# A change to a kernel

A Trainium2 kernel in Tile. Each change is traced through the code before it is run; then its result is given, and at the end why.

## The inputs

From the reference program:

~~~python
D_MODEL = 1024
BATCH = 1
SEQ = 256
DEPTH = 2
N_A = DEPTH // 2
N_B = DEPTH - N_A
D_FF = 2816
LRU_WIDTH = D_MODEL
LRU_BLOCKS = 4
LRU_BW = LRU_WIDTH // LRU_BLOCKS
CONV_W = 4
LRU_C = 8.0
N_HEADS = 16
HEAD_DIM = 64
D_ATTN = N_HEADS * HEAD_DIM
Q_BLOCK = 128
EPS = 1e-6
GRID_W = 64
CTX_LEN = 256
FOUR_GROUPS = 4
FOUR_GC = D_MODEL // 8
FOUR_WIDTH = FOUR_GROUPS * FOUR_GC
NA_HEADS = 8
NA_HEAD_DIM = D_MODEL // 16
NA_WIDTH = NA_HEADS * NA_HEAD_DIM
NA_WIN_ROWS = 8
NA_WIN_COLS = 16
POOL_SIZES = (2, 4, 8, 16)
POOL_GC = D_MODEL // len(POOL_SIZES)
MLP_HIDDEN = 4 * D_MODEL
N_MOD = 6
RMS_EPS = 1e-6
N_EVEN = (DEPTH + 1) // 2
N_ODD = DEPTH // 2
_drawn_inputs = setup_inputs
def setup_inputs(seed=0):
    out = dict(first_inputs(seed))
    for name, value in second_inputs(seed + 1).items():
        if name != "x":
            out[name + "_2"] = value
    return out
def setup_inputs(seed=0):
    import zlib
    import numpy as np
    out = dict(_drawn_inputs(seed))
    spreads = {}
    factors = {'ffn1_norm': 8.0,
     'mix_norm': 4.568,
     'a_b_r': 8.0,
     'a_b_i': 8.0,
     'kv_norm': 5.112,
     'k_norm': 8.0,
     'q_norm': 8.0,
     'ffn2_norm': 8.0,
     'norm1_g_2': 7.466,
     'norm2_g_2': 14.7,
     'q_norm_g_2': 24.853,
     'k_norm_g_2': 8.0,
     'rpb_2': 64.0,
     'pool_scale_2': 28.168}
    for name, (base, spread) in spreads.items():
        noise = np.random.default_rng([zlib.crc32(name.encode()), seed]).standard_normal(out[name].shape)
        drawn = base * np.exp(spread * noise) if base else spread * noise
        out[name] = __import__('jax').numpy.asarray(drawn.astype(out[name].dtype))
    for name, factor in factors.items():
        out[name] = (out[name] * factor).astype(out[name].dtype)
    return out
~~~

## The kernel

This version passes the check below. Parts that the changes do not touch are left out, as marked.

~~~python
from contextlib import ExitStack
import numpy as np
import concourse.bass as bass
import concourse.tile as tile
from concourse import mybir
F32 = mybir.dt.float32
F32R = mybir.dt.float32r
AF = mybir.ActivationFunctionType
ALU = mybir.AluOpType
AX = mybir.AxisListType
P = 128
S = 256
D = 1024
DFF = 2816
HID = 4096
EPS = 1e-6
BIG = 1e30
FLUSH_AT = 4
FLUSH_T = 6
TAIL = 1
AHEAD = 600
ACT, ACC = 38, 1
LS, LN = (2, 3), (2, 3)
PIN_E, PIN_M = -2, -2
PIECE = 1024
EVEN_LOAD, EVEN_PART = (6, 2), (9, 2)
STICK_LOAD, STICK_PART, STICK_Q = (8, 3), (13, 1), 2
def _chunks(n):
    out = []
    c = 0
    while c < n:
        w = min(512, n - c)
        out.append((c, w))
        c += w
    return out
def _groups(rows, w):
    kt, per = rows // P, 2048 // w
    return [(k, min(per, kt - k)) for k in range(0, kt, per)]
def _pack_tile(w, k0, nk, c0, wd):
    return w[k0 * P : (k0 + nk) * P, c0 : c0 + wd].reshape(nk, P, wd).transpose(1, 0, 2).reshape(P, nk * wd)
def _plan(rows, cols):
    off, plan = 0, []
    for c0, wd in _chunks(cols):
        parts = []
        for k0, nk in _groups(rows, wd):
            parts.append((k0, nk, off))
            off += P * nk * wd
        plan.append((c0, wd, parts))
    return plan, off
def _pack(w):
    plan, total = _plan(*w.shape)
    out = np.empty(total, w.dtype)
    for c0, wd, parts in plan:
        for k0, nk, off in parts:
            out[off : off + P * nk * wd] = _pack_tile(w, k0, nk, c0, wd).reshape(-1)
    return out
def _col(v):
    return np.asarray(v).reshape(-1, P).T
def _turned(x):
    return np.ascontiguousarray(x.T.reshape(4, 2, P, S).transpose(0, 2, 1, 3).reshape(4 * P, 2 * S))
_WEIGHTS = {}
# ... lines 62 to 75 left out
_VECS = {}
def _vec_table():
    names = []
    for l in range(2):
        names += [(f"ffn1_norm{l}", 8), (f"mix_norm{l}", 8), (f"ffn2_norm{l}", 8), (f"norm1{l}", 8), (f"norm2{l}", 8)]
        names += [(f"b_mod{l}", 48)]
    names += [("kv_norm", 8), ("conv_w", 32), ("conv_b", 8), ("b_r", 8), ("b_i", 8), ("lam", 8)]
    names += [("pool_scale", 8), ("k_norm", 1), ("q_norm", 1), ("k_norm2", 1), ("q_norm2", 1)]
    off = 0
    for n, w in names:
        _VECS[n] = (off, w)
        off += w
    return off
_NV = _vec_table()
def _layout(inputs):
# ... lines 91 to 101 left out
    def put(name, cols):
        o, w = _VECS[name]
        vec[:, o : o + w] = cols
# ... lines 105 to 118 left out
    for name, src in (("k_norm", "k_norm"), ("q_norm", "q_norm"), ("k_norm2", "k_norm_g_2"), ("q_norm2", "q_norm_g_2")):
        v = g[src].reshape(-1)
        put(name, np.concatenate([v, v]).reshape(P, 1))
    a["vec"] = vec
    for name, src in (("wr", "a_w_r"), ("wi", "a_w_i")):
        a[name] = np.ascontiguousarray(g[src][0].reshape(4, 2, P, 256).transpose(2, 0, 1, 3).reshape(P, 2048))
    a["wpool"] = np.ascontiguousarray(g["w_pool_2"][0].reshape(4, 2, P, 256).transpose(2, 0, 1, 3).reshape(P, 2048))
    rpb = g["rpb_2"][0]
    q = np.arange(64)
# ... lines 128 to 130 left out
    dc = np.clip(k[None, :] - q[:, None] + 15, 0, 30)
    bias = np.empty((2, 64, 8, 6, 64), np.float32)
    for rp in range(2):
        for s in range(6):
            bias[rp, :, :, s, :] = np.where(inside[:, None, :], rpb[:, 5 + s - rp, :][:, dc].transpose(1, 0, 2), -BIG)
    bias = bias.reshape(P, 2, 4, 384)
    a["rpb"] = np.concatenate([bias[:, :, :2], np.zeros((P, 2, 1, 384), np.float32), bias[:, :, 2:]], axis=2).reshape(P, 2 * 5 * 384)
    i = np.arange(P)
    ident = np.eye(P, dtype=np.float32)
    flip = ident[::-1]
    stick = np.zeros((P, 3, P), np.float32)
    hidden = np.where(i[:, None] + i[None, :] <= 127, -BIG, 0.0)
    stick[:, 0, :] = hidden
    stick[:, 2, :] = hidden
    n = np.arange(S)
    ang = 2.0 * np.pi * (np.outer(n, n) % S) / S
    fn = np.concatenate([np.cos(ang), np.sin(ang)], axis=1) / np.sqrt(S * P)
    fn = fn.reshape(2, P, 2 * S).transpose(1, 0, 2).reshape(P, 4 * S)
    angc = 2.0 * np.pi * (np.outer(i, i) % P) / P
    fc = np.concatenate([np.cos(angc), -np.sin(angc)], axis=1)
    pool = np.zeros((4, S, S))
    for gi, w in enumerate((2, 4, 8, 16)):
        lo, hi = np.clip(n - w // 2, 0, S), np.clip(n + w - w // 2, 0, S)
        for t in range(S):
            pool[gi, lo[t] : hi[t], t] = 1.0 / (hi[t] - lo[t])
            pool[gi, t, t] -= 1.0
    pool = pool.reshape(4, 2, P, S).transpose(2, 0, 1, 3).reshape(P, 8 * S)
    a["con"] = np.concatenate([ident, flip, stick.reshape(P, 3 * P)], axis=1).astype(np.float32)
    a["dft"] = np.concatenate([fn.astype(np.float32), g["w_four_2"][0].transpose(1, 0, 2).reshape(P, 512), fc.astype(np.float32)], axis=1)
    a["pool"] = pool.astype(np.float32)
    return a
def v2(t):
    return t.rearrange("p (b n) -> p b n", b=2)
class _Kernel:
    def __init__(self, ctx, tc, dram, out, stop=None):
        self.tc, self.nc, self.dram, self.out, self.stop = tc, tc.nc, dram, out, stop
        pool = lambda name, bufs, **k: ctx.enter_context(tc.tile_pool(name=name, bufs=bufs, **k))
        self.const = pool("const", 1)
        self.raw_p = pool("raw", 4)
        self.hi_p = pool("hi", 4)
# ... lines 171 to 173 left out
        self.junk_p = pool("junk", 1)
        self.sm_p = pool("sm", 6)
        self.ps = pool("ps", 6, space=bass.MemoryType.PSUM)
        self.pt = pool("pt", 2, space=bass.MemoryType.PSUM)
        self.background = []
        self.deferred = []
        self.marks = []
    def vec(self, name, k=0, n=None):
        o, w = _VECS[name]
        return self.vecs[:, o + k : o + (w if n is None else k + n)]
    def slot(self, name, dtype=F32, shape=(P, 512)):
        return self.act_p.tile(list(shape), dtype, tag="a", name=name)
    def pair(self):
        return self.slot("ah", F32R), self.slot("al", F32R)
    def behind(self, ins):
        return self.tc.issue_after(ins.ins)
    def ahead(self):
        return self.tc.high_priority(AHEAD)
    def next_chunk(self, name, i):
        return self.chunk(name, i, self.marks[-2:-1])
    def bank(self, name="mm"):
        return self.ps.tile([P, 512], F32, tag="mm", name=name)
    def tbank(self, name="tr"):
        return self.pt.tile([P, 512], F32, tag="tr", name=name)
    def split(self, src, hi, lo, engine=None):
        nc = self.nc
        nc.scalar.activation(out=hi, in_=src, func=AF.Copy)
        (engine or nc.vector).tensor_tensor(out=lo, in0=src, in1=hi.bitcast(F32), op=ALU.subtract)
    def raw(self, name, off, n):
        t = self.raw_p.tile([P, 2048], F32, tag="raw", name="raw")
        self.nc.sync.dma_start(t[:, :n], self.dram[name][off : off + P * n].rearrange("(p n) -> p n", p=P))
        return t
    def wsplit(self, t, n):
        hi = self.hi_p.tile([P, 2048], F32R, tag="hi", name="hi")
        lo = self.lo_p.tile([P, 2048], F32R, tag="lo", name="lo")
        for i in range(0, n, PIECE):
            sl = slice(i, min(n, i + PIECE))
            self.split(t[:, sl], hi[:, sl], lo[:, sl])
        return hi, lo
# ... lines 213 to 226 left out
    def chunk(self, name, i, pins=(), rider=None):
        _, rows, cols = _WEIGHTS[name][1:]
        plan, _ = _plan(rows, cols)
        _, wd, parts = plan[i]
        return wd, self.parts(name, parts, wd, pins, rider)
    def shifted_chunk(self, name, i, sh):
        acc = self.acc_p.tile([P, 512], F32, tag="acc", name="acc")
        def rider(k, w):
            with self.ahead():
                self.scaled_sum(acc, w, sh[:, k : k + 1], k == 0)
        return self.chunk(name, i, rider=rider), acc
    def scaled_sum(self, acc, w, s, first):
        if first:
            self.nc.vector.tensor_scalar(out=acc, in0=w, scalar1=s, scalar2=None, op0=ALU.mult)
        else:
            self.nc.vector.scalar_tensor_tensor(out=acc, in0=w, scalar=s, in1=acc, op0=ALU.mult, op1=ALU.add)
    def chunk_ff(self, name, part, c, pins=()):
        base = part * P * (D // P) * DFF
        c0, wd = _chunks(DFF)[c]
        parts = [(k0, nk, base + P * (D // P) * c0 + P * k0 * wd) for k0, nk in _groups(D, wd)]
        return wd, self.parts(name, parts, wd, pins)
    def mm_token(self, ps, a, t, w, first, last):
        nc = self.nc
        k, wh, wl = w
        ah, al = a[k // 2]
        o = (k % 2) * S + t * P
        ah, al = ah[:, o : o + P], al[:, o : o + P]
        nc.tensor.matmul(ps, lhsT=ah, rhs=wh, start=first, stop=False)
        nc.tensor.matmul(ps, lhsT=ah, rhs=wl, start=False, stop=False)
        nc.tensor.matmul(ps, lhsT=al, rhs=wh, start=False, stop=last)
    def mm_turned(self, ps, a, b, w, first, last):
        nc = self.nc
        k, wh, wl = w
        ah, al = a[k // 2]
        o = (k % 2) * S
        ah, al = ah[:, o : o + S], al[:, o : o + S]
        wh, wl = wh[:, b * P : (b + 1) * P], wl[:, b * P : (b + 1) * P]
        ps = ps[:, (b % 2) * S : (b % 2 + 1) * S]
        mm = lambda lhsT, rhs, start, stop: nc.tensor.matmul(ps, lhsT=lhsT, rhs=rhs, start=start, stop=stop, skip_group_check=True)
        mm(wh, ah, first, False)
        mm(wh, al, False, False)
        mm(wl, ah, False, last)
    def defer(self, fn):
        self.deferred.append(fn)
    def flush(self, n=None):
        todo, self.deferred = self.deferred[:n], self.deferred[len(self.deferred[:n]):]
        for fn in todo:
            fn()
    def stages(self, n, *fns, fill=None):
        fill = fill or {}
        for i in range(n + max(lag for _, lag in fns)):
            if i:
                self.flush()
            for fn, lag in reversed(fns):
                if 0 <= i - lag < n:
                    fn(i - lag)
            for fn in fill.get(i, ()):
                fn()
    def unit(self, a, t, chunk, name="mm"):
        wd, ws = chunk
        ps = self.bank(name)
        n = len(self.deferred)
        for i, w in enumerate(ws):
            if i == min(FLUSH_AT, len(ws) - 1):
                self.flush(n)
            self.mm_token(ps[:, :wd], a, t, w, i == 0, i == len(ws) - 1)
        return ps
    def lead_units(self, a, chunk, name="mm"):
        wd, ws = chunk
        ps = [self.bank(name), self.bank(name)]
        for k2 in range(len(ws) // 2):
            if k2 >= 2:
                self.flush()
            for t in range(2):
                for w in ws[2 * k2 : 2 * k2 + 2]:
                    self.mm_token(ps[t][:, :wd], a, t, w, w[0] == 0, w[0] == len(ws) - 1)
        return ps
    def turned(self, a, chunk, done, name="mm", lead=False):
        wd, ws = chunk
        nb = wd // S
# ... lines 307 to 327 left out
    def transpose4(self, src, n=4):
        ps = self.tbank()
        for j in range(n):
            self.nc.tensor.transpose(ps[:, j * P : (j + 1) * P], src[:, j * P : (j + 1) * P], self.ident)
        return ps
    def split_tr(self, src, dst, half, t):
        ps = self.transpose4(src)
        for j in range(2):
            if t == 0:
                dst[2 * half + j] = self.pair()
            tr = ps[:, j * S : (j + 1) * S].rearrange("p (b n) -> p b n", b=2)
            hi, lo = (v2(z)[:, :, t * P : (t + 1) * P] for z in dst[2 * half + j])
            self.split(tr, hi, lo)
    def squares(self, k2, src):
        sq = self.slot("sq")
        self.nc.scalar.activation(out=sq, in_=src, func=AF.Square)
        if k2 == 0:
            self.acc_sq = sq
        else:
            self.nc.gpsimd.tensor_tensor(out=self.acc_sq, in0=self.acc_sq, in1=sq, op=ALU.add)
    def fold(self, sq):
        self.nc.gpsimd.tensor_tensor(out=sq[:, 0:S], in0=sq[:, 0:S], in1=sq[:, S : 2 * S], op=ALU.add)
        return sq[:, 0:S]
    def rstd(self, parts, tag="rs"):
        nc = self.nc
        ps = self.tbank()
# ... lines 354 to 358 left out
        ms = self.sm_p.tile([P, 2], F32, tag="ms", name="ms")
        rs = self.sm_p.tile([P, 2], F32, tag=tag, name="rs")
# ... lines 361 to 366 left out
    def spread(self, diag):
        ps = self.tbank()
        self.nc.tensor.matmul(ps[:, 0:S], lhsT=self.ones, rhs=diag[:, 0:S], start=True, stop=True)
        return ps[:, 0:S]
    def later_norm(self, parts, want, done):
        def one():
            with self.ahead():
                rs, diag = self.rstd(parts)
            if not want:
                done(rs, None)
                return
            def two():
                r = self.slot("R")
                with self.ahead():
                    self.nc.scalar.activation(out=r[:, 0:S], in_=self.spread(diag), func=AF.Copy)
                    done(rs, r[:, 0:S])
            self.defer(two)
        self.defer(one)
    def gained(self, src, k2, gain, turn=False):
        nc = self.nc
        hi, lo = self.pair()
        for b in range(2):
            g = gain[:, 2 * k2 + b : 2 * k2 + b + 1]
            sl = slice(b * S, (b + 1) * S)
            s = src[:, sl][:, ::-1] if turn else src[:, sl]
            nc.scalar.activation(out=hi[:, sl], in_=s, func=AF.Copy, scale=g)
            nc.vector.scalar_tensor_tensor(
                out=lo[:, sl], in0=s, scalar=g, in1=hi[:, sl].bitcast(F32), op0=ALU.mult, op1=ALU.subtract
            )
        return hi, lo
    def set_norm(self, rs, r):
        self.rs, self.R = rs, r
    def prep(self, gain, k2, xT, want=True):
        xT[k2] = self.gained(self.x[k2], k2, self.vec(gain))
        self.squares(k2, self.x[k2])
        if k2 == 3:
            self.later_norm([self.fold(self.acc_sq)], want, self.set_norm)
    def load(self):
        nc = self.nc
        con = self.const.tile([P, 5 * P], F32, name="con")
        self.x = [self.const.tile([P, 512], F32, name=f"x{k}") for k in range(4)]
        self.vecs = self.const.tile([P, _NV], F32, name="vecs")
        nc.scalar.dma_start(self.vecs, self.dram["vec"])
        for k in range(4):
            nc.sync.dma_start(self.x[k], self.dram["x"][k * P : (k + 1) * P])
        nc.scalar.dma_start(con, self.dram["con"])
        self.mhalf = self.const.tile([P, 16], F32, name="mhalf")
        nc.gpsimd.memset(self.mhalf, -0.5)
        self.ones = self.const.tile([P, P], F32, name="ones")
        nc.gpsimd.memset(self.ones, 1.0)
        self.ident = con[:, 0:P]
        self.flip = con[:, P : 2 * P]
        self.stick_mask = con[:, 2 * P : 5 * P].rearrange("p (b n) -> p b n", b=3)
    def tick(self):
        if self.background:
            self.background.pop(0)()
    def residual(self, k2, ps, scale):
        nc = self.nc
        x = self.x[k2]
        if isinstance(scale, float):
            nc.vector.scalar_tensor_tensor(out=x, in0=ps, scalar=scale, in1=x, op0=ALU.mult, op1=ALU.add)
            return
        for b in range(2):
            sl = slice(b * S, (b + 1) * S)
            nc.vector.scalar_tensor_tensor(
                out=x[:, sl], in0=ps[:, sl], scalar=scale[:, 2 * k2 + b : 2 * k2 + b + 1], in1=x[:, sl], op0=ALU.mult, op1=ALU.add
            )
    def by_token(self, out, ps, op=ALU.mult):
        self.nc.vector.tensor_tensor(out=v2(out), in0=v2(ps), in1=self.R.unsqueeze(1).to_broadcast([P, 2, S]), op=op)
    def ffn(self, a_name, b_name, xT, after, before=None, inject=None, first=False):
        nc = self.nc
        nch = len(_chunks(DFF))
        hT, s_ = [None] * (DFF // S), {}
        def gate_done(c, j, ps):
            s = s_[j] = self.slot("s")
            self.by_token(s, ps)
            nc.scalar.activation(out=s, in_=s, func=AF.Silu)
            nc.gpsimd.tensor_tensor(out=v2(s), in0=v2(s), in1=self.R.unsqueeze(1).to_broadcast([P, 2, S]), op=ALU.mult)
        def up_done(c, j, ps):
            s = s_.pop(j)
            nc.vector.tensor_tensor(out=s, in0=ps, in1=s, op=ALU.mult)
            hi, lo = hT[2 * c + j] = self.pair()
            self.split(s, hi, lo)
# ... lines 450 to 463 left out
        self.gemm2(b_name, hT, 0.5, after)
    def gemm2(self, name, aT, scale, after):
        _, rows, cols = _WEIGHTS[name][1:]
        plan, _ = _plan(rows, cols)
        np_ = len(plan[0][2])
        marks = self.marks[-2:]
        lead = np_ - min(TAIL, np_)
        order = [(i, j) for i in range(lead) for j in range(2)] + [(i, j) for j in range(2) for i in range(lead, np_)]
        step = 0
        for h in range(2):
            _, wd, parts = plan[h]
            banks, tiles = [None, None], {}
            for i, j in order:
# ... lines 477 to 488 left out
                if i == np_ - 1:
                    self.residual(2 * h + j, banks[j], scale)
                    after(2 * h + j)
    def gemm2_parts(self, name, aT, scale, after):
        _, rows, cols = _WEIGHTS[name][1:]
        plan, _ = _plan(rows, cols)
        tiles = {}
        def load(h, i, pins=()):
            _, wd, parts = plan[h]
            tiles[h, i] = self.parts(name, parts[i : i + 1], wd, pins)
        def part(h, i, j):
            n = len(self.deferred)
            ps = self.bank("o")
            if (h, i) not in tiles:
                load(h, i)
            ws = tiles[h, i]
            for b in range(2):
                for w in ws:
                    self.mm_turned(ps, aT, 2 * j + b, w, w is ws[0], w is ws[-1])
            self.flush(n)
            self.residual(2 * h + j, ps, scale)
            if i == len(plan[h][2]) - 1:
                after(2 * h + j)
        return load, part
    def decay_rate(self):
        nc = self.nc
        t = lambda n: self.const.tile([P, 8], F32, name=n)
        lam = self.vec("lam")
        neg, ab, q, den, z, z2, acc = (t(f"lam{i}") for i in range(7))
        self.rate4, self.rate8 = t("rate4"), t("rate8")
        nc.gpsimd.tensor_scalar(out=neg, in0=lam, scalar1=-1.0, scalar2=None, op0=ALU.mult)
        nc.vector.tensor_tensor(out=ab, in0=neg, in1=lam, op=ALU.max)
        nc.scalar.activation(out=q, in_=ab, func=AF.Sigmoid, scale=-1.0)
        nc.gpsimd.tensor_scalar(out=den, in0=q, scalar1=-1.0, scalar2=2.0, op0=ALU.mult, op1=ALU.add)
        nc.vector.reciprocal(out=den, in_=den)
        nc.gpsimd.tensor_tensor(out=z, in0=q, in1=den, op=ALU.mult)
        nc.gpsimd.tensor_tensor(out=z2, in0=z, in1=z, op=ALU.mult)
        nc.gpsimd.memset(acc, 2.0 / 19)
        for n in range(8, -1, -1):
            nc.gpsimd.tensor_tensor(out=acc, in0=acc, in1=z2, op=ALU.mult)
            nc.gpsimd.tensor_scalar(out=acc, in0=acc, scalar1=2.0 / (2 * n + 1), scalar2=None, op0=ALU.add)
        nc.gpsimd.tensor_tensor(out=acc, in0=acc, in1=z, op=ALU.mult)
        nc.gpsimd.tensor_scalar(out=neg, in0=neg, scalar1=0.0, scalar2=None, op0=ALU.max)
        nc.gpsimd.tensor_tensor(out=acc, in0=acc, in1=neg, op=ALU.add)
        nc.gpsimd.tensor_scalar(out=self.rate4, in0=acc, scalar1=4.0, scalar2=None, op0=ALU.mult)
        nc.gpsimd.tensor_scalar(out=self.rate8, in0=acc, scalar1=-8.0, scalar2=None, op0=ALU.mult)
    def const_raw(self, name, n, width):
        per = 2048 // width
        out = []
        for i in range(0, n, per):
            m = min(per, n - i)
            t = self.raw_p.tile([P, 2048], F32, tag="raw", name=name)
            self.nc.sync.dma_start(t[:, : m * width], self.dram[name][:, i * width : (i + m) * width])
            out += [t[:, j * width : (j + 1) * width] for j in range(m)]
        return out
    def rglru(self, xT, after):
# ... lines 545 to 567 left out
        def gate_done(c, j, ps):
            self.by_token(gT[2 * c + j], ps)
# ... lines 570 to 612 left out
        def gated():
            self.flush()
            with self.behind(i3):
                for b in range(4):
                    nc.scalar.activation(out=gT[b], in_=gT[b], func=AF.Gelu_apprx_tanh)
            for b in range(4):
                y = self.slot("y")
                nc.gpsimd.tensor_tensor(out=y, in0=gT[b], in1=rec[b], op=ALU.mult)
                aT[b] = self.pair()
                self.split(y, *aT[b])
        self.context_gemm(gated)
        self.gemm2("wout", aT, 1.0, after)
    def head_scale(self, ps, rs, r):
        nc = self.nc
        sq = self.slot("sq")
        mark = nc.scalar.activation(out=sq, in_=ps, func=AF.Square, scale=1.0 if rs is None else rs)
        nc.vector.tensor_reduce(out=r, in_=sq.rearrange("p (h d) -> p h d", h=8), axis=AX.X, op=ALU.add)
        nc.gpsimd.tensor_scalar(out=r, in0=r, scalar1=1.0 / 64, scalar2=EPS, op0=ALU.mult, op1=ALU.add)
        nc.gpsimd.tensor_tensor(out=r, in0=r, in1=self.mhalf[:, 0:8], op=ALU.pow)
        if rs is not None:
            nc.gpsimd.tensor_scalar(out=r, in0=r, scalar1=rs, scalar2=None, op0=ALU.mult)
        return mark
    def heads_out(self, n, gain, dst, t, soon=False):
        def later():
            tr = self.transpose4(n)
            for j in range(2):
                self.nc.scalar.activation(
                    out=dst[j].rearrange("p (c n) -> p c n", c=2)[:, :, t * P : (t + 1) * P],
                    in_=tr[:, j * 256 : (j + 1) * 256].rearrange("p (c n) -> p c n", c=2), func=AF.Copy, scale=gain,
                )
        if soon:
            self.defer(later)
        else:
            self.defer(lambda: self.defer(later))
    def head_norm(self, ps, rs, gain, dst, t):
        r = self.sm_p.tile([P, 8], F32, tag="hr", name="hr")
        mark = self.head_scale(ps, rs, r)
        n = self.slot("n")
        self.nc.vector.tensor_tensor(
            out=n.rearrange("p (h d) -> p h d", h=8), in0=ps.rearrange("p (h d) -> p h d", h=8),
            in1=r.unsqueeze(2).to_broadcast([P, 8, 64]), op=ALU.mult,
        )
        self.heads_out(n, gain, dst, t)
        return mark
    def head_raw(self, ps, rs, gain, dst, t, r):
        n = self.slot("n")
        self.nc.scalar.activation(out=n, in_=ps, func=AF.Copy)
        self.heads_out(n, gain, dst, t, True)
        return self.head_scale(ps, rs, r)
    def kv_prep(self):
        self.kv_aT = [self.gained(self.x[k2], k2, self.vec("kv_norm"), True) for k2 in range(4)]
        rs = self.rs
        def turn():
            ps = self.tbank()
            self.nc.tensor.matmul(ps[:, 0:2], lhsT=self.flip, rhs=rs, start=True, stop=True)
            self.kv_rs = self.sm_p.tile([P, 2], F32, tag="rsr", name="rsr", bufs=1)
            self.nc.vector.tensor_copy(out=self.kv_rs, in_=ps[:, 0:2])
        self.defer(turn)
    def kv_gemm(self):
# ... lines 672 to 674 left out
        for c in range(4):
            ch = self.chunk("kv", c)
            for r in range(2):
                rs = self.kv_rs[:, 1 - r : 2 - r]
                ps = self.unit(self.kv_aT, r, ch)
                if c < 2:
                    self.head_norm(ps, rs, self.vec("k_norm"), self.kT[2 * c : 2 * c + 2], r)
                else:
                    nc.scalar.activation(out=self.v[r][c - 2], in_=ps, func=AF.Copy, scale=rs)
    def stick(self, xT, after):
        nc = self.nc
        qT = [self.slot("qT") for _ in range(4)]
        qr, pin = {}, [None, None]
        def q_done(c, t, ps):
            qr[c, t] = self.sm_p.tile([P, 8], F32, tag=f"qr{c}{t}", name="qr", bufs=1)
            self.marks.append(self.head_raw(ps, self.rs[:, t : t + 1], self.qgain, qT[2 * c : 2 * c + 2], t, qr[c, t]))
        for t, ps in enumerate(self.lead_units(xT, self.chunk("wq", 0))):
            q_done(0, t, ps)
        wq = self.chunk("wq", 1)
        q_unit = lambda t: q_done(1, t, self.unit(xT, t, wq))
        q_unit(0)
        aT = [None] * 4
        o, zm, p_, wt = {}, {}, {}, {}
        flat = lambda a: a.rearrange("p b n -> p (b n)")
        def scores(h):
            pair, base = h // 2, 64 * (h % 2)
            rows = slice(base, base + 64)
            q = qT[pair // 2][rows, (pair % 2) * S : (pair % 2 + 1) * S]
            k = self.kT[pair // 2][rows, (pair % 2) * S : (pair % 2 + 1) * S]
            z = self.bank("z")
            nc.tensor.matmul(z[:, 0:256], lhsT=q[:, P:S], rhs=k, start=True, stop=True)
            nc.tensor.matmul(z[:, 256:384], lhsT=q[:, 0:P], rhs=k[:, P:S], start=True, stop=True)
            zm = self.zm[h % len(self.zm)]
            for t, b0, b1 in ((1, 0, 2), (0, 2, 3)):
                pin[0] = nc.vector.scalar_tensor_tensor(
                    out=zm[:, b0:b1, 1:129], in0=z[:, b0 * P : b1 * P].rearrange("p (b n) -> p b n", b=b1 - b0),
                    scalar=qr[h // 8, t][:, h % 8 : h % 8 + 1], in1=self.stick_mask[:, b0:b1], op0=ALU.mult, op1=ALU.add,
                )
            p, sg = self.slot("p", F32, (P, 3, 129)), self.slot("sg", F32, (P, 3, P))
            nc.scalar.activation(out=p, in_=zm, func=AF.Sigmoid, scale=-1.0)
            pin[1] = nc.scalar.activation(out=sg, in_=zm[:, :, 1:129], func=AF.Sigmoid)
            nc.vector.tensor_tensor_scan(
                out=flat(p), data0=flat(p), data1=flat(self.first_one), initial=0.0, op0=ALU.mult, op1=ALU.add
            )
            nc.gpsimd.tensor_tensor(out=sg, in0=sg, in1=p[:, :, 0:128], op=ALU.mult)
            p_[h] = flat(sg)
        def turn(h):
            tr = self.transpose4(p_.pop(h), 3)
            wt[h] = self.slot("wT", F32, (P, 384))
            if h % 2:
                nc.scalar.activation(out=wt[h], in_=tr[:, 0:384], func=AF.Copy)
            else:
                nc.vector.tensor_copy(out=wt[h], in_=tr[:, 0:384])
        def weigh(h):
            half, hh = divmod(h, 8)
            if hh == 0:
                o[half] = [self.bank("o"), self.bank("o")]
            wT = wt.pop(h)
            v = [self.v[r][half][:, hh * 64 : (hh + 1) * 64] for r in range(2)]
            od = [o[half][t][:, hh * 64 : (hh + 1) * 64] for t in range(2)]
            nc.tensor.matmul(od[1], lhsT=wT[:, 0:P], rhs=v[0], start=True, stop=False)
            nc.tensor.matmul(od[1], lhsT=wT[:, P : 2 * P], rhs=v[1], start=False, stop=True)
            nc.tensor.matmul(od[0], lhsT=wT[:, 2 * P : 3 * P], rhs=v[1], start=True, stop=True)
            if hh == 7:
                for t in range(2):
                    s = self.slot("s")
                    nc.scalar.activation(out=s, in_=o[half][t], func=AF.Copy)
                    self.defer(lambda t=t, s=s: self.split_tr(s, aT, half, t))
        load, part = self.gemm2_parts("wo", aT, 1.0, after)
        fill = {STICK_Q: [lambda: q_unit(1)]}
        for n in range(2):
            fill.setdefault(STICK_LOAD[0] + STICK_LOAD[1] * n, []).append(lambda n=n: load(n, 0, list(pin)))
            for j in range(2):
                fill.setdefault(STICK_PART[0] + STICK_PART[1] * (2 * n + j), []).append(lambda n=n, j=j: part(n, 0, j))
        self.stages(16, (scores, 0), (turn, LS[0]), (weigh, LS[1]), fill=fill)
        self.flush()
        for h in range(2):
            for j in range(2):
                part(h, 1, j)
    def mod_pieces(self, l):
        nc = self.nc
        pieces = []
        def piece(n):
            w = self.raw(f"mod{l}", n * P * 2 * D, 2 * D)
            for s, cols in [(self.silu_c, self.mod[l])] + ([(self.silu_x, self.modx)] if l == 0 and n < 8 else []):
                for b in range(2):
                    junk = self.junk_p.tile([P, D], F32, tag="junk", name="junk")
                    nc.vector.tensor_tensor_reduce(
                        out=junk, in0=w[:, b * D : (b + 1) * D], in1=s, scale=1.0, scalar=0.0, op0=ALU.mult, op1=ALU.add,
                        accum_out=cols[:, 2 * n + b : 2 * n + b + 1],
                    )
        for n in range(24):
            pieces.append(lambda n=n: piece(n))
            if l == 0 and n == 7:
                pieces += [lambda: (self.ctx_gain(), self.context_prep()), self.context_turn]
        pieces.append(lambda: self.mod_done(l))
        return pieces
    def ctx_gain(self):
        self.nc.gpsimd.tensor_tensor(out=self.modx, in0=self.modx, in1=self.vec("b_mod0", 0, 16), op=ALU.add)
        self.nc.gpsimd.tensor_scalar(out=self.Gx, in0=self.modx[:, 8:16], scalar1=1.0, scalar2=None, op0=ALU.add)
        self.nc.gpsimd.tensor_tensor(out=self.Gx, in0=self.Gx, in1=self.vec("norm10"), op=ALU.mult)
    def mod_done(self, l):
        nc = self.nc
        m = self.mod[l]
        nc.gpsimd.tensor_tensor(out=m, in0=m, in1=self.vec(f"b_mod{l}"), op=ALU.add)
        for i in range(2):
            g = self.G[l][i]
            nc.gpsimd.tensor_scalar(out=g, in0=m[:, 24 * i + 8 : 24 * i + 16], scalar1=1.0, scalar2=None, op0=ALU.add)
            nc.gpsimd.tensor_tensor(out=g, in0=g, in1=self.vec(f"norm{i + 1}{l}"), op=ALU.mult)
        if l:
            nc.gpsimd.tensor_tensor(out=m[:, 16:24], in0=m[:, 16:24], in1=self.vec("pool_scale"), op=ALU.mult)
    def modulated(self, n, k2, G, sh):
        nc = self.nc
        hi, lo = self.pair()
        v = self.slot("v")
        for b in range(2):
            sl, k = slice(b * S, (b + 1) * S), slice(2 * k2 + b, 2 * k2 + b + 1)
            self.last = nc.scalar.activation(out=hi[:, sl], in_=n[:, sl], func=AF.Identity, scale=G[:, k], bias=sh[:, k])
            nc.vector.tensor_scalar(out=v[:, sl], in0=n[:, sl], scalar1=G[:, k], scalar2=sh[:, k], op0=ALU.mult, op1=ALU.add)
        nc.vector.tensor_tensor(out=lo, in0=v, in1=hi.bitcast(F32), op=ALU.subtract)
        return hi, lo
    def prep_mod(self, l, which, k2, ops):
# ... lines 797 to 805 left out
        nc.scalar.activation(out=sq, in_=self.x[3], func=AF.Square)
        def done(rs, r):
            self.set_norm(rs, r)
            for k in range(4):
                n = self.slot("n")
                nc.gpsimd.tensor_tensor(out=v2(n), in0=v2(self.x[k]), in1=r.unsqueeze(1).to_broadcast([P, 2, S]), op=ALU.mult)
                ops[1][k] = self.modulated(n, k, G, sh)
                self.marks.append(self.last)
        self.later_norm([self.sq3, sq[:, 0:S], sq[:, S : 2 * S]], True, done)
    def mlp(self, l, ops, after):
# ... lines 816 to 818 left out
        def done(c, j, ps):
            r = self.slot("r")
            nc.scalar.activation(out=r, in_=ps, func=AF.Relu)
            nc.vector.tensor_tensor(out=r, in0=ps, in1=r, op=ALU.mult)
            hT[2 * c + j] = self.pair()
            self.split(r, *hT[2 * c + j])
        def first_done(j, ps):
            s, r = self.slot("s"), self.slot("r")
            self.by_token(s, ps)
            for b in range(2):
                sl, col = slice(b * S, (b + 1) * S), shw[:, 2 * j + b : 2 * j + b + 1]
                nc.scalar.activation(out=r[:, sl], in_=s[:, sl], func=AF.Relu, bias=col)
                nc.vector.scalar_tensor_tensor(out=r[:, sl], in0=s[:, sl], scalar=col, in1=r[:, sl], op0=ALU.add, op1=ALU.mult)
            hT[j] = self.pair()
            self.split(r, *hT[j])
        ch, acc = self.shifted_chunk(a, 0, self.mod[l][:, 24:32])
        shw = self.sm_p.tile([P, 4], F32, tag="shw", name="shw", bufs=1)
# ... lines 836 to 850 left out
    def context_prep(self):
        nc = self.nc
        src = [self.slot("ctx") for _ in range(4)]
        for k in range(4):
            nc.sync.dma_start(src[k], self.dram["ctx"][k * P : (k + 1) * P])
            self.squares(k, src[k])
        self.ctx_n = src
        def done(rs, r):
            for n in src:
                nc.gpsimd.tensor_tensor(out=v2(n), in0=v2(n), in1=r.unsqueeze(1).to_broadcast([P, 2, S]), op=ALU.mult)
        self.later_norm([self.fold(self.acc_sq)], True, done)
    def context_turn(self):
        self.ctx_aT = [self.modulated(n, k, self.Gx, self.modx[:, 0:8]) for k, n in enumerate(self.ctx_n)]
# ... lines 864 to 878 left out
    def even(self, ops, after):
        nc = self.nc
        f = [None, None]
        qT = [self.slot("q2") for _ in range(2)]
        kT = [self.slot("k2") for _ in range(2)]
        v = [self.slot("v2") for _ in range(2)]
        def evac(c, t, ps):
            if c == 0:
                nc.scalar.activation(out=f[t], in_=ps, func=AF.Copy)
            elif c == 1:
                self.head_norm(ps, None, self.qgain2, qT, t)
            elif c == 2:
                self.head_norm(ps, None, self.vec("k_norm2"), kT, t)
            else:
                nc.scalar.activation(out=v[t], in_=ps, func=AF.Copy)
        ch, acc = self.shifted_chunk("wie", 1, self.mod[0][:, 0:8])
        shw = self.slot("shw")
        def shift():
            ps = self.tbank()
            nc.tensor.matmul(ps, lhsT=self.ones, rhs=acc, start=True, stop=True)
            nc.scalar.activation(out=shw, in_=ps, func=AF.Copy)
        self.defer(shift)
        for t, ps in enumerate(self.lead_units(ops[0], ch)):
# ... lines 902 to 906 left out
        for t, ps in enumerate(self.lead_units(xT, ch)):
# ... lines 908 to 914 left out
        fn = [four[:, 0:512], four[:, 512:1024]]
        wf, fc = four[:, 1024:1536], four[:, 1536:1792]
        aT = [None] * 4
        o, l, pp, pt, pin = [None, None], [None, None], {}, {}, [None, None]
        def scores(i):
            t, h = divmod(i, 8)
            if h == 0:
                l[t] = self.sm_p.tile([P, 8], F32, tag=f"l{t}", name="l", bufs=1)
            pair, base = h // 2, 64 * (h % 2)
            rows, cols = slice(base, base + 64), slice((pair % 2) * S, (pair % 2 + 1) * S)
            q = qT[pair // 2][rows, cols][:, t * P : (t + 1) * P]
            sc = self.bank("sc")
            ks = (kT, self.kx) if h % 4 < 2 else (self.kx, kT)
            for n, kk in enumerate(ks):
                nc.tensor.matmul(sc[:, n * S : (n + 1) * S], lhsT=q, rhs=kk[pair // 2][rows, cols], start=True, stop=True)
            b0, b1 = ((0, 2), (1, 2), (2, 3), (2, 4))[h % 4]
            off = 0 if t else 128
            bz = bias[h // 4].rearrange("p (b n) -> p b n", b=5)[:, b0 : b1 + 1 : b1 - b0, off : off + 256]
            s, p = self.slot("s"), self.slot("p")
            m = self.sm_p.tile([P, 1], F32, tag="m", name="m")
            pin[0] = nc.vector.tensor_tensor_reduce(
                out=s.rearrange("p (b n) -> p b n", b=2), in0=sc.rearrange("p (b n) -> p b n", b=2), in1=bz, scale=-1.0, scalar=BIG,
                op0=ALU.add, op1=ALU.min, accum_out=m,
            )
            pin[1] = nc.scalar.activation(out=p, in_=s, func=AF.Exp, bias=m, scale=-1.0, accum_out=l[t][:, h : h + 1])
            pp[i] = p
        def turn(i):
            tr = self.transpose4(pp.pop(i))
            pt[i] = self.slot("pT")
            nc.scalar.activation(out=pt[i], in_=tr, func=AF.Copy)
# ... lines 945 to 963 left out
        def f_unit(t):
            if t == 0:
                f_unit.w = self.chunk("wie", 0)
            f[t] = self.slot("f")
            evac(0, t, self.unit(xT, t, f_unit.w))
        def four_w():
            for i in range(2):
                ps = self.bank("cw")
                nc.tensor.matmul(ps, lhsT=fc[:, i * P : (i + 1) * P], rhs=wf, start=True, stop=True)
                t = self.slot("cw")
                nc.scalar.activation(out=t, in_=ps, func=AF.Copy)
                cw.append(t)
# ... lines 976 to 984 left out
            def later():
                for i in range(2):
                    nc.tensor.matmul(
                        of[g2][:, gg * S : (gg + 1) * S], lhsT=cw[i][:, gr * P : (gr + 1) * P], rhs=a[:, i * S : (i + 1) * S], start=i == 0, stop=i == 1
                    )
                if gg == 0:
                    return
                aT[g2] = self.pair()
                self.split(of[g2], *aT[g2])
            self.defer(later)
        load, part = self.gemm2_parts("woe", aT, self.mod[0][:, 16:24], after)
        f_unit(0)
        fill = {0: [lambda: f_unit(1)], 1: [four_w]}
# ... lines 998 to 1021 left out
    def odd(self, u, after):
# ... lines 1023 to 1027 left out
        for i in range(2):
            acc = self.acc_p.tile([P, 512], F32, tag="acc", name="acc")
# ... lines 1030 to 1046 left out
        for gi in range(4):
            z = self.slot("z")
            for t in range(2):
# ... lines 1050 to 1053 left out
                )
            zs.append(z)
        for gi in range(4):
            ps = self.bank("o")
            for b in range(2):
                for t in range(2):
                    nc.tensor.matmul(
                        ps[:, b * S : (b + 1) * S], lhsT=zs[gi][:, t * 256 + b * P : t * 256 + (b + 1) * P],
                        rhs=pm[gi][:, t * S : (t + 1) * S], start=t == 0, stop=t == 1,
# ... lines 1063 to 1065 left out
    def setup(self):
        nc = self.nc
        tl = lambda n, w: self.const.tile([P, w], F32, name=n)
        self.mod, self.modx = [tl("mod0", 48), tl("mod1", 48)], tl("modx", 16)
        self.G = [[tl(f"G{l}{i}", 8) for i in range(2)] for l in range(2)]
        self.Gx = tl("Gx", 8)
        self.qgain, self.qgain2 = tl("qgain", 1), tl("qgain2", 1)
        nc.gpsimd.tensor_scalar(out=self.qgain, in0=self.vec("q_norm"), scalar1=0.125, scalar2=None, op0=ALU.mult)
        nc.gpsimd.tensor_scalar(out=self.qgain2, in0=self.vec("q_norm2"), scalar1=0.125, scalar2=None, op0=ALU.mult)
        c = self.const.tile([P, 2 * D], F32, name="c")
        nc.sync.dma_start(c, self.dram["c"].partition_broadcast(P))
        nc.scalar.activation(out=c, in_=c, func=AF.Silu)
        self.silu_c, self.silu_x = c[:, 0:D], c[:, D : 2 * D]
        self.decay_rate()
        self.first_one = self.const.tile([P, 3, 129], F32, name="first")
        nc.gpsimd.memset(self.first_one, 0.0)
        nc.gpsimd.memset(self.first_one[:, 0:3:2, 0:1], 1.0)
        self.zm = []
        for i in range(3):
            z = self.const.tile([P, 3, 129], F32, name=f"zm{i}")
            nc.gpsimd.memset(z[:, 0:3:2, 0:1], BIG)
            nc.gpsimd.memset(z[:, 1:2, 0:1], -BIG)
            self.zm.append(z)
    def run(self):
        stop = self.stop
        new = lambda: [None] * 4
        self.load()
        a = new()
        for k in range(4):
            self.prep("ffn1_norm0", k, a)
        self.setup()
        self.background = self.mod_pieces(0) + self.mod_pieces(1)
        first = [
            ("ffn1_0", lambda xT, after: self.ffn("f1a0", "f1b0", xT, after, first=True), "mix_norm0", True),
            ("mix_0", lambda xT, after: self.rglru(xT, after), "ffn2_norm0", True),
            ("ffn2_0", lambda xT, after: self.ffn("f2a0", "f2b0", xT, after), "ffn1_norm1", True),
            ("ffn1_1", lambda xT, after: self.ffn("f1a1", "f1b1", xT, after, self.kv_prep, self.kv_gemm), "mix_norm1", False),
            ("mix_1", lambda xT, after: self.stick(xT, after), "ffn2_norm1", True),
            ("ffn2_1", lambda xT, after: self.ffn("f2a1", "f2b1", xT, after), None, None),
        ]
        two = lambda: (new(), new())
        for name, phase, gain, want in first:
            b = new() if gain is not None else two()
            if name == stop:
                phase(a, self.emit)
                return
            if gain is not None:
                phase(a, lambda k2: self.prep(gain, k2, b, want))
            else:
                phase(a, lambda k2: self.prep_mod(0, 0, k2, b))
            a = b
        b = two()
        self.even(a, self.emit if stop == "m0" else lambda k2: self.prep_mod(0, 1, k2, b))
        if stop == "m0":
            return
        a, b = b, new()
        self.mlp(0, a, self.emit if stop == "out0" else lambda k2: self.odd_prep(k2, b))
        if stop == "out0":
            return
        a, b = b, two()
        self.odd(a, self.emit if stop == "m1" else lambda k2: self.prep_mod(1, 1, k2, b))
        if stop == "m1":
            return
        self.mlp(1, b, self.emit)
    def emit(self, k2):
        self.nc.sync.dma_start(self.out[k2 * P : (k2 + 1) * P], self.x[k2])
def _build(arrays, stop=None):
    import concourse.bacc as bacc
    nc = bacc.Bacc("TRN2", target_bir_lowering=False, num_devices=1)
    dram = {n: nc.dram_tensor(f"in_{n}_dram", a.shape, mybir.dt.from_np(a.dtype), kind="ExternalInput").ap() for n, a in arrays.items()}
    out = nc.dram_tensor("out_0_dram", (4 * P, 2 * S), F32, kind="ExternalOutput").ap()
    with tile.TileContext(nc, schedule_with_timeline_sim=True) as tc, ExitStack() as ctx:
        _Kernel(ctx, tc, dram, out, stop).run()
    return nc
def kernel(**inputs):
    from concourse.bass_utils import run_bass_kernel_spmd
    arrays = _layout(inputs)
    nc = _build(arrays)
    r = run_bass_kernel_spmd(nc, [{f"in_{n}_dram": a for n, a in arrays.items()}], core_ids=[0])
    return r.results[0]["out_0_dram"].reshape(4, P, 2, S).transpose(3, 0, 2, 1).reshape(1, S, D)
~~~

## The check

Each version is built for the chip and then run in the instruction-level simulator with its race detector on. The run must end, and the outputs must be finite and agree with the reference within bounds. A version can fail by a data race, a semaphore race, a deadlock, NaN or inf, wrong values, a read of memory that it has not written, or a refusal by the build. The simulator fills memory that was never written with NaN and refuses most reads of bytes that still belong to an earlier tile. Tile gives a tile its slot at its first write; tiles of one tag take their slots in the order in which the code first writes them, while other ready work may be reordered; a deadlock over slots is found when the kernel is built.

## Change 1, to the kernel above

~~~diff
--- before.py
+++ after.py
@@ -24,7 +24,8 @@
 PIN_E, PIN_M = -2, -2
 PIECE = 1024
 EVEN_LOAD, EVEN_PART = (6, 2), (9, 2)
-STICK_LOAD, STICK_PART, STICK_Q = (8, 3), (13, 1), 2
+STICK_LOAD, STICK_PART, STICK_Q = (8, 11), (13, 14, 15, 16), (None, 2)
+SOON = False
 def _chunks(n):
     out = []
     c = 0
@@ -138,10 +139,7 @@
     i = np.arange(P)
     ident = np.eye(P, dtype=np.float32)
     flip = ident[::-1]
-    stick = np.zeros((P, 3, P), np.float32)
     hidden = np.where(i[:, None] + i[None, :] <= 127, -BIG, 0.0)
-    stick[:, 0, :] = hidden
-    stick[:, 2, :] = hidden
     n = np.arange(S)
     ang = 2.0 * np.pi * (np.outer(n, n) % S) / S
     fn = np.concatenate([np.cos(ang), np.sin(ang)], axis=1) / np.sqrt(S * P)
@@ -155,7 +153,7 @@
             pool[gi, lo[t] : hi[t], t] = 1.0 / (hi[t] - lo[t])
             pool[gi, t, t] -= 1.0
     pool = pool.reshape(4, 2, P, S).transpose(2, 0, 1, 3).reshape(P, 8 * S)
-    a["con"] = np.concatenate([ident, flip, stick.reshape(P, 3 * P)], axis=1).astype(np.float32)
+    a["con"] = np.concatenate([ident, flip, hidden], axis=1).astype(np.float32)
     a["dft"] = np.concatenate([fn.astype(np.float32), g["w_four_2"][0].transpose(1, 0, 2).reshape(P, 512), fc.astype(np.float32)], axis=1)
     a["pool"] = pool.astype(np.float32)
     return a
@@ -403,7 +401,7 @@
             self.later_norm([self.fold(self.acc_sq)], want, self.set_norm)
     def load(self):
         nc = self.nc
-        con = self.const.tile([P, 5 * P], F32, name="con")
+        con = self.const.tile([P, 3 * P], F32, name="con")
         self.x = [self.const.tile([P, 512], F32, name=f"x{k}") for k in range(4)]
         self.vecs = self.const.tile([P, _NV], F32, name="vecs")
         nc.scalar.dma_start(self.vecs, self.dram["vec"])
@@ -416,7 +414,7 @@
         nc.gpsimd.memset(self.ones, 1.0)
         self.ident = con[:, 0:P]
         self.flip = con[:, P : 2 * P]
-        self.stick_mask = con[:, 2 * P : 5 * P].rearrange("p (b n) -> p b n", b=3)
+        self.hidden = con[:, 2 * P : 3 * P]
     def tick(self):
         if self.background:
             self.background.pop(0)()
@@ -644,7 +642,7 @@
             self.defer(later)
         else:
             self.defer(lambda: self.defer(later))
-    def head_norm(self, ps, rs, gain, dst, t):
+    def head_norm(self, ps, rs, gain, dst, t, soon=False):
         r = self.sm_p.tile([P, 8], F32, tag="hr", name="hr")
         mark = self.head_scale(ps, rs, r)
         n = self.slot("n")
@@ -652,13 +650,8 @@
             out=n.rearrange("p (h d) -> p h d", h=8), in0=ps.rearrange("p (h d) -> p h d", h=8),
             in1=r.unsqueeze(2).to_broadcast([P, 8, 64]), op=ALU.mult,
         )
-        self.heads_out(n, gain, dst, t)
+        self.heads_out(n, gain, dst, t, soon)
         return mark
-    def head_raw(self, ps, rs, gain, dst, t, r):
-        n = self.slot("n")
-        self.nc.scalar.activation(out=n, in_=ps, func=AF.Copy)
-        self.heads_out(n, gain, dst, t, True)
-        return self.head_scale(ps, rs, r)
     def kv_prep(self):
         self.kv_aT = [self.gained(self.x[k2], k2, self.vec("kv_norm"), True) for k2 in range(4)]
         rs = self.rs
@@ -684,17 +677,15 @@
     def stick(self, xT, after):
         nc = self.nc
         qT = [self.slot("qT") for _ in range(4)]
-        qr, pin = {}, [None, None]
+        pin = [None, None]
         def q_done(c, t, ps):
-            qr[c, t] = self.sm_p.tile([P, 8], F32, tag=f"qr{c}{t}", name="qr", bufs=1)
-            self.marks.append(self.head_raw(ps, self.rs[:, t : t + 1], self.qgain, qT[2 * c : 2 * c + 2], t, qr[c, t]))
+            self.marks.append(self.head_norm(ps, self.rs[:, t : t + 1], self.qgain, qT[2 * c : 2 * c + 2], t, SOON))
         for t, ps in enumerate(self.lead_units(xT, self.chunk("wq", 0))):
             q_done(0, t, ps)
         wq = self.chunk("wq", 1)
         q_unit = lambda t: q_done(1, t, self.unit(xT, t, wq))
-        q_unit(0)
         aT = [None] * 4
-        o, zm, p_, wt = {}, {}, {}, {}
+        o, p_, wt = {}, {}, {}
         flat = lambda a: a.rearrange("p b n -> p (b n)")
         def scores(h):
             pair, base = h // 2, 64 * (h % 2)
@@ -702,21 +693,17 @@
             q = qT[pair // 2][rows, (pair % 2) * S : (pair % 2 + 1) * S]
             k = self.kT[pair // 2][rows, (pair % 2) * S : (pair % 2 + 1) * S]
             z = self.bank("z")
-            nc.tensor.matmul(z[:, 0:256], lhsT=q[:, P:S], rhs=k, start=True, stop=True)
-            nc.tensor.matmul(z[:, 256:384], lhsT=q[:, 0:P], rhs=k[:, P:S], start=True, stop=True)
-            zm = self.zm[h % len(self.zm)]
-            for t, b0, b1 in ((1, 0, 2), (0, 2, 3)):
-                pin[0] = nc.vector.scalar_tensor_tensor(
-                    out=zm[:, b0:b1, 1:129], in0=z[:, b0 * P : b1 * P].rearrange("p (b n) -> p b n", b=b1 - b0),
-                    scalar=qr[h // 8, t][:, h % 8 : h % 8 + 1], in1=self.stick_mask[:, b0:b1], op0=ALU.mult, op1=ALU.add,
-                )
-            p, sg = self.slot("p", F32, (P, 3, 129)), self.slot("sg", F32, (P, 3, P))
-            nc.scalar.activation(out=p, in_=zm, func=AF.Sigmoid, scale=-1.0)
-            pin[1] = nc.scalar.activation(out=sg, in_=zm[:, :, 1:129], func=AF.Sigmoid)
-            nc.vector.tensor_tensor_scan(
-                out=flat(p), data0=flat(p), data1=flat(self.first_one), initial=0.0, op0=ALU.mult, op1=ALU.add
+            nc.tensor.matmul(z[:, 0:S], lhsT=self.mask[:, 0:P], rhs=self.mask[:, P : 3 * P], start=True, stop=False, skip_group_check=True)
+            nc.tensor.matmul(z[:, 0:P], lhsT=q[:, 0:P], rhs=k[:, P:S], start=False, stop=False, skip_group_check=True)
+            nc.tensor.matmul(z[:, P : 3 * P], lhsT=q[:, P:S], rhs=k, start=False, stop=True, skip_group_check=True)
+            p, st, sg = self.stay[h % len(self.stay)], self.slot("st", F32, (P, 3, 129)), self.slot("sg", F32, (P, 3, P))
+            z3 = z[:, 0:384].rearrange("p (b n) -> p b n", b=3)
+            nc.scalar.activation(out=p[:, :, 1:129], in_=z3, func=AF.Sigmoid, scale=-1.0)
+            pin[1] = nc.scalar.activation(out=sg, in_=z3, func=AF.Sigmoid)
+            pin[0] = nc.vector.tensor_tensor_scan(
+                out=flat(st), data0=flat(p), data1=flat(self.fresh), initial=0.0, op0=ALU.mult, op1=ALU.add
             )
-            nc.gpsimd.tensor_tensor(out=sg, in0=sg, in1=p[:, :, 0:128], op=ALU.mult)
+            nc.gpsimd.tensor_tensor(out=sg, in0=sg, in1=st[:, :, 0:128], op=ALU.mult)
             p_[h] = flat(sg)
         def turn(h):
             tr = self.transpose4(p_.pop(h), 3)
@@ -732,20 +719,26 @@
             wT = wt.pop(h)
             v = [self.v[r][half][:, hh * 64 : (hh + 1) * 64] for r in range(2)]
             od = [o[half][t][:, hh * 64 : (hh + 1) * 64] for t in range(2)]
-            nc.tensor.matmul(od[1], lhsT=wT[:, 0:P], rhs=v[0], start=True, stop=False)
-            nc.tensor.matmul(od[1], lhsT=wT[:, P : 2 * P], rhs=v[1], start=False, stop=True)
-            nc.tensor.matmul(od[0], lhsT=wT[:, 2 * P : 3 * P], rhs=v[1], start=True, stop=True)
+            nc.tensor.matmul(od[0], lhsT=wT[:, 0:P], rhs=v[1], start=True, stop=True)
+            nc.tensor.matmul(od[1], lhsT=wT[:, P : 2 * P], rhs=v[0], start=True, stop=False)
+            nc.tensor.matmul(od[1], lhsT=wT[:, 2 * P : 3 * P], rhs=v[1], start=False, stop=True)
             if hh == 7:
                 for t in range(2):
                     s = self.slot("s")
                     nc.scalar.activation(out=s, in_=o[half][t], func=AF.Copy)
                     self.defer(lambda t=t, s=s: self.split_tr(s, aT, half, t))
         load, part = self.gemm2_parts("wo", aT, 1.0, after)
-        fill = {STICK_Q: [lambda: q_unit(1)]}
+        fill = {}
+        at = lambda step, fn: fill.setdefault(step, []).append(fn)
+        for t, step in enumerate(STICK_Q):
+            if step is None:
+                q_unit(t)
+            else:
+                at(step, lambda t=t: q_unit(t))
         for n in range(2):
-            fill.setdefault(STICK_LOAD[0] + STICK_LOAD[1] * n, []).append(lambda n=n: load(n, 0, list(pin)))
+            at(STICK_LOAD[n], lambda n=n: load(n, 0, list(pin)))
             for j in range(2):
-                fill.setdefault(STICK_PART[0] + STICK_PART[1] * (2 * n + j), []).append(lambda n=n, j=j: part(n, 0, j))
+                at(STICK_PART[2 * n + j], lambda n=n, j=j: part(n, 0, j))
         self.stages(16, (scores, 0), (turn, LS[0]), (weigh, LS[1]), fill=fill)
         self.flush()
         for h in range(2):
@@ -1077,15 +1070,19 @@
         nc.scalar.activation(out=c, in_=c, func=AF.Silu)
         self.silu_c, self.silu_x = c[:, 0:D], c[:, D : 2 * D]
         self.decay_rate()
-        self.first_one = self.const.tile([P, 3, 129], F32, name="first")
-        nc.gpsimd.memset(self.first_one, 0.0)
-        nc.gpsimd.memset(self.first_one[:, 0:3:2, 0:1], 1.0)
-        self.zm = []
+        self.fresh = self.const.tile([P, 3, 129], F32, name="fresh")
+        nc.gpsimd.memset(self.fresh, 0.0)
+        nc.gpsimd.memset(self.fresh[:, 0:2, 0:1], 1.0)
+        self.stay = []
         for i in range(3):
-            z = self.const.tile([P, 3, 129], F32, name=f"zm{i}")
-            nc.gpsimd.memset(z[:, 0:3:2, 0:1], BIG)
-            nc.gpsimd.memset(z[:, 1:2, 0:1], -BIG)
-            self.zm.append(z)
+            p = self.const.tile([P, 3, 129], F32, name=f"stay{i}")
+            nc.gpsimd.memset(p[:, 0:2, 0:1], 0.0)
+            nc.gpsimd.memset(p[:, 2:3, 0:1], 1.0)
+            self.stay.append(p)
+        self.mask = self.const.tile([P, 3 * P], F32R, name="mask")
+        nc.scalar.activation(out=self.mask[:, 0:P], in_=self.ident, func=AF.Copy)
+        for i in (1, 2):
+            nc.scalar.activation(out=self.mask[:, i * P : (i + 1) * P], in_=self.hidden, func=AF.Copy)
     def run(self):
         stop = self.stop
         new = lambda: [None] * 4
~~~

### Trace

1. Hunks in order.
 - Constants: `STICK_LOAD`, `STICK_PART`, `STICK_Q` become explicit step tuples; `SOON = False` is new.
 - `_layout`: `con` becomes ident, flip, hidden, 384 columns instead of 640.
 - `load`: `con` tile is `[P, 3 * P]`; `self.hidden` replaces `self.stick_mask`.
 - `head_norm`: gains `soon`, passed to `heads_out`; `head_raw` is removed.
 - `stick`, query part: `q_done` calls `head_norm(..., SOON)`; tags `qr{c}{t}` go; `q_unit(0)` moves to the `STICK_Q` loop.
 - `scores`: the mask enters PSUM by a matmul of `self.mask`; block order changes; `zm` is replaced by `stay`, and the scan writes a new slot `st`.
 - `weigh`: `wT` block indices are permuted.
 - Fill table: built with `at`.
 - `setup`: `fresh`, three `stay` tiles and `mask` (F32R) replace `first_one` and `zm`.

2. Fill steps. Old loads ran at 8 and 11, parts at 13, 14, 15, 16, and `q_unit(1)` at 2. The new tuples `(8, 11)`, `(13, 14, 15, 16)` and `(None, 2)` give the same steps. `at(step, lambda t=t: q_unit(t))` binds t. The stage loop runs i = 0..18, so every key is reached. Nothing lost here.

3. `con`. ident, flip and hidden are each 128 by 128, giving (128, 384), equal to `[P, 3 * P]`. `self.hidden = con[:, 2 * P : 3 * P]` is the third. The shapes agree.

4. Mask matmul. `lhsT=self.mask[:, 0:P]` is the identity and the rhs is hidden twice, so `z[:, 0:S]` receives hidden in blocks 0 and 1. Both operands are F32R, written by `nc.scalar.activation(..., func=AF.Copy)` in `setup`, the same kind of producer as `split`. Does accumulation hold? The Trainium skill's PSUM page says a first matmul clears the written-bits of the whole bank for its quadrants, and a later one without the flag adds where the bit is set and overwrites where it is clear. Columns 0:128 are set, so q times k adds. `z[:, P : 3 * P]` adds on 128:256 and overwrites on 256:384, which nothing has written since the clear. All three writes cover the same 128 output partitions. The values are the score plus -1e30 or the bare score.

5. Row tiles. The q matmuls use 64 rows starting at base 0 or 64, the mask uses all 128. Within one bank both q matmuls share one base, and the mask's 128 rows include those rows, so it is not a disjoint row tile beside them. No conflict shown.

6. Block algebra. Block 0 is query half 0 against `k[:, P:S]`, hidden; block 1 is half 1 against `k[:, 0:P]`, hidden; block 2 is half 1 against `k[:, P:S]`, unmasked. Before, blocks 0, 1, 2 held half 1 first keys (hidden), half 1 second keys (open), half 0 second keys (hidden). The same three products, permuted.

7. Scan. The state is `st = p * state + fresh`. Heads: block 0 has p = 0, fresh = 1, so 1; block 1 the same; block 2 has p = 1, fresh = 0, so it carries block 1's last product. Thus block 2 continues block 1, as half 1 needs. `st[:, :, 0:128]` is the product before each key. Masked keys give p = 1 and sg = 0. `weigh` pairs block 0 with `v[1]` into `od[0]`, block 1 with `v[0]` and block 2 with `v[1]` into `od[1]`: right.

8. `stay` reuse. Head h writes `p[:, :, 1:129]` on tile h % 3; head 3 rewrites tile 0 after the scan of head 0 reads it, an order Tile derives. Column 0 is set by the memsets in `setup`; all 387 elements are written before the scan. Slots: `st` and `sg` replace `p` and `sg`, still two of tag "a" per head. Space: -1024 bytes for `con`, +1536 for `mask`, minus four small `qr` tiles; the total cannot be formed, and the growth is about 0.4 KiB.

9. Scale. Before, `qr` multiplied the scores after the matmul; now `head_norm` multiplies `ps` by r, and `heads_out` applies `qgain`. `head_scale` includes `rs` in r. Algebraically equal.

10. Who writes `qT` before `scores(0)`? `heads_out` with `soon` true does `self.defer(later)`; otherwise `self.defer(lambda: self.defer(later))`. The old `head_raw` passed True, so one flush ran `later`. The new call passes `SOON`, False, so two flushes are needed. Are there two?
 - `lead_units(xT, chunk 0)`: `len(ws)` is 8 (1024 rows), so k2 runs 0..3 and flushes at k2 = 2 and 3. Both happen before it returns, hence before any `q_done`.
 - `q_done(0, 0)` and `q_done(0, 1)`: the list ends with wrappers A0, A1.
 - `self.chunk("wq", 1)`: only loads weights; its `parts` body is left out, but its printed callers give no sign of a flush.
 - Loop over `STICK_Q`: t = 0 is None, so `q_unit(0)` runs. In `unit`, `n = len(self.deferred)` counts A0 and A1, and at i = 4 `self.flush(n)` runs them. `flush` takes `todo` out first, then calls each; A0 and A1 append L0 and L1 to the remaining list. Those stay unrun, as only i = 4 flushes.
 - `q_done(1, 0)` appends B0. The list is L0, L1, B0.
 - `gemm2_parts` only defines functions; `at` only fills the dictionary.
 - `stages`: i = 0 has `if i:` false, so no flush. `scores(0)` runs, since lag 0 makes `0 <= 0 < 16`.

11. What does `scores(0)` read? pair = 0, base = 0, `q = qT[0][0:64, 0:256]`, then matmuls with `q[:, 0:P]` and `q[:, P:S]`. `qT[0]` is a `self.slot("qT")` whose only writer is the activation in `later`, through `dst=qT[0:2]`. L0 and L1 write it at the flush of i = 1, one step after the read was issued in code. Could scheduling rescue it? Dependencies follow code order, so the later write is at best ordered after this read; no read-after-write edge exists. Had the old path run, the list after the lead would be L0, L1, and the flush inside `q_unit(0)` would have written both halves first. So the old order was closed, and the new one is not.

12. Remaining places. i = 1 flushes L0, L1 (and B0 into its own wrapper) before `scores(1)`, so head 1 reads written data. `qT[2:4]` from t = 0 is written at i = 2's flush; `q_unit(1)` at step 2 needs two further flushes, done by about i = 4, well before head 8. Only head 0 is affected. `kT` comes from the previous phase through unchanged `head_norm` calls.

13. Weighing. The masking, scan, block permutation and PSUM flags hold. The fault is certain on every schedule: the first score matmuls read `qT[0]` in code before its only write. That tile has no slot or holds unwritten or foreign bytes at that time, so the expected first symptom is a read of memory not written. A stop during the build or NaN downstream is the lesser alternative.

Verdict before the run: it reads memory that it has not written, or goes out of bounds (chance of passing: 4 in 100).

### Result

The version read memory that it had not written, or went out of bounds.

~~~text
RuntimeError: Attempt to read data for sbuf tensor qT_8107 (id: 818) accessed memory that's potentially conflicting with
  - al_7221 (line 183, 
~~~

## Trying a fix

Steps 10 and 11 found this. `qT_8107` is the tile `scores(0)` reads early; `al_7221` is the earlier tile whose bytes conflict, and line 183 belongs to it. The message is cut there. `SOON = False` set it off; one flush must suffice, as for `head_raw`.

~~~diff
--- before.py
+++ after.py
@@ -26,5 +26,5 @@
 EVEN_LOAD, EVEN_PART = (6, 2), (9, 2)
 STICK_LOAD, STICK_PART, STICK_Q = (8, 11), (13, 14, 15, 16), (None, 2)
-SOON = False
+SOON = True
 def _chunks(n):
     out = []
~~~

The flush inside `q_unit(0)` now runs both `later` functions, so both halves of `qT[0:2]` are written before `scores(0)`. The other query tiles are written at steps 1 and 3, before head 8. Tile count and space stay the same. The remaining risk is a fault in `scores` that this read hid: the F32R mask accumulated with 64-row matmuls, or the reordered slots. The block algebra and scan recount correctly, so a pass is likely. Chance of passing: 87 in 100.

The patched version passed the check.

The pass confirms that one flush is enough for the first query tiles; the patched version was not run on a chip. It cures the fault by moving the write ahead of the read. It gives up only the extra flush between `head_norm` and the query transposes. The printed `kv_gemm` still defers twice and shows no place to mend. The mask and the slot order passed together, with no run of either alone.

## Why change 1 failed

The rule is code order of first write and read: a tile gets its slot at its first write, and no write-before-read edge can form for a read that comes earlier in code. Before the change, `head_raw` passed True to `heads_out`, which protected these lines. A chip would be harmed too (not run): head 0's scores would come from bytes that are not its queries.

The trace in hindsight. Steps 10 and 11 decided it, and both hold. The recounted numbers hold too: eight weights per `wq` chunk, stages 0 to 18, and growth of 1536 - 1024 = 512 bytes less 128 for the four `qr` tiles. Step 12's aside that i = 1 flushes B0 "into its own wrapper" is misworded: B0 is the wrapper, and that flush queues its `later`, which the flush of i = 2 runs, as the step then says. Step 10's remark that loading `wq` chunk 1 flushes nothing rested on left-out `parts`; the failing result agrees with it. On the choice in step 13 between unwritten and foreign bytes, the message points to foreign ones. The patched version keeps the mask, scan and block order of steps 4 to 7, so its pass bears them out together for this check, not for the chip.

To carry over. When a change alters how many times a write is deferred, count the flushes between queueing it and the first read, including loops whose first trip skips the flush.
